# A change to a kernel

A Trainium2 kernel in Tile for eight cores. Each change is traced through the code before it is run; then its result is given, and at the end why.

## The inputs

From the reference program:

~~~python
D_MODEL = 2048
BATCH = 1
SEQ = 256
DEPTH = 1
GDN_HEADS = 8
GDN_HEAD_DIM = 128
GDN_WIDTH = GDN_HEADS * GDN_HEAD_DIM
CONV_WIDTH = 4
GDN_CHUNK = 64
MOBA_HEADS = 8
MOBA_HEAD_DIM = 128
MOBA_WIDTH = MOBA_HEADS * MOBA_HEAD_DIM
MOBA_BLOCK = 256
MOBA_TOPK = 3
MOBA_QCHUNK = 128
NORM_EPS = 1e-6
NEG_INF = -1e30
SPLITS = (3 * GDN_WIDTH, GDN_WIDTH, GDN_HEADS, GDN_HEADS, 3 * MOBA_WIDTH, MOBA_WIDTH, D_MODEL, D_MODEL)
IN_WIDTH = 3 * GDN_WIDTH + GDN_WIDTH + 2 * GDN_HEADS + 3 * MOBA_WIDTH + MOBA_WIDTH + 2 * D_MODEL
kernel_name = "hybrid_gdn_moba_gated_merge"
_drawn_inputs = setup_float32
def setup_float32(seed: int = 0) -> dict:
    key = jax.random.key(0)
    ks = jax.random.split(key, 12)
    f32 = jnp.float32
    x = jax.random.normal(ks[0], (BATCH, SEQ, D_MODEL), f32)
    pre_norm_w = 1.0 + 0.05 * jax.random.normal(ks[1], (DEPTH, D_MODEL), f32)
    w_in = jax.random.normal(ks[2], (DEPTH, D_MODEL, IN_WIDTH), f32) * (D_MODEL ** -0.5)
    conv_w = jax.random.normal(ks[3], (DEPTH, CONV_WIDTH, 3 * GDN_WIDTH), f32) * (CONV_WIDTH ** -0.5)
    a_log = jnp.log(jax.random.uniform(ks[4], (DEPTH, GDN_HEADS), f32, minval=1.0, maxval=16.0))
    dt = jnp.exp(jax.random.uniform(ks[5], (DEPTH, GDN_HEADS), f32, minval=np.log(1e-3), maxval=np.log(1e-1)))
    dt_bias = dt + jnp.log(-jnp.expm1(-dt))
    gdn_norm_w = 1.0 + 0.05 * jax.random.normal(ks[6], (DEPTH, GDN_HEAD_DIM), f32)
    w_branch_a = jax.random.normal(ks[7], (DEPTH, GDN_WIDTH, D_MODEL), f32) * (GDN_WIDTH ** -0.5)
    w_branch_b = jax.random.normal(ks[8], (DEPTH, MOBA_WIDTH, D_MODEL), f32) * (MOBA_WIDTH ** -0.5)
    w_out = jax.random.normal(ks[9], (DEPTH, D_MODEL, D_MODEL), f32) * (D_MODEL ** -0.5)
    post_norm_w = 1.0 + 0.05 * jax.random.normal(ks[10], (DEPTH, D_MODEL), f32)
    return {"x": x, "pre_norm_w": pre_norm_w, "w_in": w_in, "conv_w": conv_w, "a_log": a_log,
            "dt_bias": dt_bias, "gdn_norm_w": gdn_norm_w, "w_branch_a": w_branch_a,
            "w_branch_b": w_branch_b, "w_out": w_out, "post_norm_w": post_norm_w}
def setup_float32(seed=0):
    import zlib
    import numpy as np
    out = dict(_drawn_inputs(seed))
    spreads = {}
    factors = {}
    for name, (base, spread) in spreads.items():
        noise = np.random.default_rng([zlib.crc32(name.encode()), seed]).standard_normal(out[name].shape)
        drawn = base * np.exp(spread * noise) if base else spread * noise
        out[name] = __import__('jax').numpy.asarray(drawn.astype(out[name].dtype))
    for name, factor in factors.items():
        out[name] = (out[name] * factor).astype(out[name].dtype)
    return out
def setup_inputs():
    return {k: jnp.asarray(v).astype(jnp.bfloat16) for k, v in setup_float32(0).items()}
~~~

## The kernel

This version passes the check below.

~~~python
from concourse import mybir
import concourse.bass as bass
from concourse.libnrt import (
    TRN2_NUM_CORES_PER_NODE as NODE,
    PhysicalAddress,
    get_dma_mask_from_physical,
    logical_to_physical_core_id,
)
from concourse.kernels.custom_comms.operand import DstId, remote_transfer
ALU = mybir.AluOpType
ACTF = mybir.ActivationFunctionType
AX = mybir.AxisListType
BF = mybir.dt.bfloat16
F32 = mybir.dt.float32
F16 = mybir.dt.float16
SYNC = mybir.DependencyInfo(mybir.DependencyClass.Sync, mybir.DependencyReason.DATA)
NEG = -1e30
EPS = 1e-6
MESH = ("core_a", "core_b", "hbm")
def input_shard_spec():
    return {
        "w_branch_a": (None, None, MESH),
        "w_branch_b": (None, None, MESH),
        "w_out": (None, None, MESH),
        "post_norm_w": (None, MESH),
        "a_log": (None, MESH),
        "dt_bias": (None, MESH),
    }
def pair_plan(node_id_4):
    phys = [logical_to_physical_core_id(lg, node_id_4, trn_type="TRN2") for lg in range(NODE)]
    out = {}
    for lg, ps in enumerate(phys):
        taken, writes = 0, []
        for pd in phys[lg - lg % 2:lg - lg % 2 + 2]:
            free = get_dma_mask_from_physical(ps, pd) & ~taken
            mine = [e for e in range(16) if free >> e & 1][:8]
            assert len(mine) == 8
            m = sum(1 << e for e in mine)
            taken |= m
            writes.append((pd, m))
        out[ps] = (lg % 2, writes)
    return out
def root_plan(node_id_4):
    phys = [logical_to_physical_core_id(lg, node_id_4, trn_type="TRN2") for lg in range(NODE)]
    out = {}
    for lg, ps in enumerate(phys):
        pd = phys[lg - lg % 8]
        free = get_dma_mask_from_physical(ps, pd)
        mine = [e for e in range(16) if free >> e & 1][:8]
        assert len(mine) == 8
        out[ps] = (lg % 8, pd, sum(1 << e for e in mine))
    return out
def kernel(tc, ins, outs):
    nc = tc.nc
    x = ins["x"][0]
    w_in = ins["w_in"][0].rearrange("(k p) c -> p k c", p=128)
    groups = [list(range(8))]
    pairs = [pair_plan(i) for i in range(2)]
    roots = [root_plan(i) for i in range(2)]
    n_arms = NODE if pairs[0] == pairs[1] and roots[0] == roots[1] else 4 * NODE
    with tc.sbuf_pool(name="sb", bufs=1) as sb, tc.psum_pool(name="ps", bufs=1) as ps, tc.manual_schedule():
        mixer(tc, nc, ins, outs, x, w_in, groups, pairs, roots, n_arms, sb, ps)
def mixer(tc, nc, ins, outs, x, w_in, groups, pairs, roots, n_arms, sb, ps):
    def T(shape, dt, name, **kw):
        return sb.tile(shape, dt, name=name, **kw)
    BUFS = {"tr": 1, "pj": 3, "g": 4}
    def P(shape, tag, name, dt=F32):
        return ps.tile(shape, dt, name=name, tag=tag, bufs=BUFS[tag])
    flying = []
    def load(out, in_, depth=3, eng=nc.sync):
        d = eng.dma_start(out=out, in_=in_)
        if len(flying) >= depth:
            e = flying[-depth]
            tc.add_manual_dep(d.ins, e.ins.name, SYNC, reason="DMA turn")
        flying.append(d)
        return d
    nc.scalar.preload_act_table_set("natural_log_exp_and_others")
    prow = T([16, 128], BF, "prow")
    nc.scalar.dma_start(out=prow[:], in_=ins["pre_norm_w"][0].rearrange("(k p) -> k p", p=128))
    xt = T([128, 2, 2048], BF, "xt")
    xr = x.rearrange("(t p) d -> p t d", p=128)
    def load_x(c, eng):
        load(xt[:, :, c * 512:(c + 1) * 512], xr[:, :, c * 512:(c + 1) * 512], 8, eng)
    load_x(0, nc.sync)
    load_x(1, nc.sync)
    load_x(2, nc.sync)
    load_x(3, nc.sync)
    pid = nc.sync.partition_id()
    par = pid % 2
    pc0 = (pid // 2) * 256
    W = {}
    quarters = [(4 * q, 4) for q in range(4)]
    def load_w(name, col, parts, depth=3):
        if name not in W:
            W[name] = T([128, 16, 256], BF, name)
        for k, n in parts:
            load(W[name][:, k:k + n, :], w_in[:, k:k + n, bass.ds(col, 256)], depth)
    load_w("w1", pc0 + 1024 + par * 1024, ((0, 2), (2, 2), (4, 3), (7, 3), (10, 3), (13, 3)), 8)
    wba = T([128, 16, 16], BF, "wba")
    load(wba[:], w_in[:, :, 4096:4112], 8)
    sc2 = T([128, 2], BF, "sc2")
    nc.sync.dma_start(out=sc2[:, 0:1], in_=ins["a_log"][:, :].to_broadcast([128, 1]))
    nc.sync.dma_start(out=sc2[:, 1:2], in_=ins["dt_bias"][:, :].to_broadcast([128, 1]))
    load_w("w2", pc0 + par * 3072, quarters, 5)
    load_w("w3", pc0 + 4112 + par * 1024, quarters)
    load_w("w4", pc0 + 4112 + 2048 + par * 1024, quarters)
    load_w("wga", pid * 256 + 8208, quarters)
    wa = T([128, 8, 256], BF, "wa")
    war = ins["w_branch_a"][0].rearrange("(h p) c -> p h c", p=128)
    wb = T([128, 8, 256], BF, "wb")
    wbr = ins["w_branch_b"][0].rearrange("(h p) c -> p h c", p=128)
    load_w("wgb", pid * 256 + 8208 + 2048, quarters)
    for h in range(2):
        load(wa[:, 4 * h:4 * h + 4, :], war[:, 4 * h:4 * h + 4, :])
    for h in range(2):
        load(wb[:, 4 * h:4 * h + 4, :], wbr[:, 4 * h:4 * h + 4, :])
    wo = T([128, 16, 256], BF, "wo")
    wor = ins["w_out"][0].rearrange("(h p) c -> p h c", p=128)
    for h in range(4):
        load(wo[:, h * 4:(h + 1) * 4, :], wor[:, h * 4:(h + 1) * 4, :])
    pnw = T([128, 256], BF, "pnw")
    load(pnw[:], ins["post_norm_w"][:, :].to_broadcast([128, 256]))
    ones_b = T([128, 128], BF, "ones_b")
    nc.gpsimd.memset(ones_b[:], 1.0)
    identb = T([128, 128], BF, "identb")
    nc.gpsimd.affine_select(out=identb[:], in_=ones_b[:], pattern=[[-1, 128]], compare_op=ALU.is_equal,
                            fill=0.0, base=0, channel_multiplier=1)
    ones_f = T([128, 128], F32, "ones_f")
    nc.vector.memset(ones_f[:], 1.0)
    zb = T([128, 128], BF, "zb")
    nc.vector.memset(zb[:], 0.0)
    half_p = T([128, 2], F32, "half_p")
    nc.vector.memset(half_p[:], 0.5)
    half_n = T([128, 2], F32, "half_n")
    nc.vector.memset(half_n[:], -0.5)
    eps2 = T([128, 2], F32, "eps2")
    nc.vector.memset(eps2[:], EPS)
    rows = T([16, 128], BF, "rows")
    nc.vector.memset(rows[:], 0.0)
    rec = [T([128, 2, 260], BF, f"rec{i}") for i in range(4)]
    nc.vector.memset(rec[0][:, :, 0:4], 0.0)
    nc.vector.memset(rec[1][:, :, 0:4], 0.0)
    ev_a = T([128, 8, 256], BF, "ev_a")
    ev_b = T([128, 8, 256], BF, "ev_b")
    ev_m = T([128, 8, 256], BF, "ev_m")
    ev_n = [T([128, 8, 128], BF, f"ev_n{t}") for t in range(2)]
    ev_y = [T([128, 17, 65], F32, f"ev_y{c}") for c in range(2)]
    for e in ev_y:
        nc.vector.memset(e[:, 0:16, :], 0.0)
        nc.vector.memset(e[:, 16:17, :], 4 * EPS)
    pid_v = nc.vector.partition_id()
    warm = P([128, 128], "g", "warm")
    for i in range(19):
        nc.tensor.matmul(warm[:], lhsT=identb[:], rhs=identb[:], start=(i == 0), stop=(i == 18))
    pid_p = nc.gpsimd.partition_id()
    for s in (1, 2, 0):
        nc.gpsimd.dma_start(out=rows[4 * s:4 * s + 4, :],
                            in_=ins["conv_w"][0][:, bass.ds(pid_p * 128 + s * 1024, 128)])
    nc.gpsimd.dma_start(out=rows[12:13, :], in_=ins["gdn_norm_w"][:, :])
    cc_cm = tc.collective(replica_groups=groups, sems=13,
                          shared_outs=[r[:] for r in (*rec, ev_a, ev_b, ev_m, *ev_n, *ev_y)])
    cc = cc_cm.__enter__()
    tri_b = T([128, 128], BF, "tri_b")
    nc.gpsimd.affine_select(out=tri_b[:], in_=ones_b[:], pattern=[[1, 128]], compare_op=ALU.is_ge,
                            fill=0.0, base=0, channel_multiplier=-1)
    m_incl = T([128, 128], BF, "m_incl")
    nc.gpsimd.affine_select(out=m_incl[:], in_=zb[:], pattern=[[-1, 128]], compare_op=ALU.is_ge,
                            fill=NEG, base=0, channel_multiplier=1)
    tri_s = T([128, 128], F32, "tri_s")
    nc.gpsimd.affine_select(out=tri_s[:], in_=ones_f[:], pattern=[[1, 128]], compare_op=ALU.is_gt,
                            fill=0.0, base=0, channel_multiplier=-1)
    bd = T([128, 128], BF, "bd")
    bv = bd[:].rearrange("p (n b) -> p n b", b=16)
    nc.gpsimd.affine_select(out=bv, in_=ones_b[:].rearrange("p (n b) -> p n b", b=16), pattern=[[-16, 8], [0, 16]],
                            compare_op=ALU.is_ge, fill=0.0, base=0, channel_multiplier=1)
    nc.gpsimd.affine_select(out=bv, in_=bv, pattern=[[16, 8], [0, 16]],
                            compare_op=ALU.is_ge, fill=0.0, base=15, channel_multiplier=-1)
    bdc = T([128, 128], BF, "bdc")
    nc.gpsimd.tensor_tensor(bdc[:], ones_b[:], bd[:], ALU.subtract)
    identh = T([128, 128], F16, "identh")
    nc.gpsimd.tensor_copy(identh[:], identb[:])
    pcol = T([128, 16], F32, "pcol")
    ssx = T([128, 3, 2], F32, "ssx")
    junk = T([128, 1024], BF, "junk")
    hT = T([128, 16, 256], BF, "hT")
    def turn(c):
        pt = P([128, 4, 256], "g", f"pt{c}", BF)
        for k in range(4):
            for t in range(2):
                nc.tensor.transpose(pt[:, k, t * 128:(t + 1) * 128],
                                    xt[:, t, (4 * c + k) * 128:(4 * c + k + 1) * 128], identb[:])
        for k in range(4):
            nc.vector.tensor_scalar(hT[:, 4 * c + k, :], pt[:, k, :], pcol[:, 4 * c + k:4 * c + k + 1], None,
                                    op0=ALU.mult)
        if c != 2:
            c0 = min(c, 2)
            for t in range(2):
                nc.scalar.activation(junk[:, 0:(c + 1 - c0) * 512], xt[:, t, c0 * 512:(c + 1) * 512], ACTF.Square,
                                     scale=2048 ** -0.5, accum_out=ssx[:, c0, t:t + 1])
    first = {}
    def sec0(k0, n):
        for j in range(2):
            if j not in first:
                first[j] = P([128, 256], "pj", f"pp0{j}")
            for k in range(k0, k0 + n):
                nc.tensor.matmul(first[j][:], lhsT=W["w1"][:, k, j * 128:(j + 1) * 128], rhs=hT[:, k, :],
                                 start=(k == 0), stop=(k == 15))
    ps_r = P([128, 16], "pj", "ps_r", BF)
    nc.tensor.transpose(ps_r[:], prow[:], identb[0:16, 0:16])
    nc.vector.tensor_copy(pcol[:], ps_r[:])
    turn(0)
    turn(1)
    turn(2)
    turn(3)
    ms = T([128, 2], F32, "ms")
    ms0 = T([128, 2], F32, "ms0")
    nc.gpsimd.tensor_tensor(ms0[:], ssx[:, 0, :], eps2[:], ALU.add)
    ms1 = T([128, 2], F32, "ms1")
    nc.gpsimd.tensor_tensor(ms1[:], ssx[:, 1, :], ms0[:], ALU.add)
    rstd = T([128, 2], F32, "rstd")
    lnm = T([128, 2], F32, "lnm")
    for t in range(2):
        nc.scalar.activation(lnm[:, t:t + 1], ssx[:, 2, t:t + 1], ACTF.Ln, bias=ms1[:, t:t + 1])
    rhl = T([128, 2, 2], BF, "rhl")
    nc.scalar.activation(rhl[:, 0, :], lnm[:], ACTF.Exp, scale=-0.5)
    nc.scalar.activation(rstd[:], lnm[:], ACTF.Exp, scale=-0.5)
    nc.gpsimd.tensor_tensor(rhl[:, 1, :], rstd[:], rhl[:, 0, :], ALU.subtract)
    sec0(0, 2)
    sec0(2, 2)
    sec0(4, 3)
    sec0(7, 3)
    sec0(10, 3)
    ps_c = P([128, 16], "g", "ps_c", BF)
    nc.tensor.transpose(ps_c[:], rows[:], identb[0:16, 0:16])
    ccol = T([128, 16], F32, "ccol")
    nc.vector.tensor_copy(ccol[:], ps_c[:])
    hw = T([128, 1], F32, "hw")
    nc.vector.tensor_scalar(hw[:], ccol[:, 12:13], 0.5, None, op0=ALU.mult)
    ps_rb = P([128, 256], "g", "ps_rb")
    for t in range(2):
        for i in range(2):
            nc.tensor.matmul(ps_rb[:, t * 128:(t + 1) * 128], lhsT=rhl[:, i, t:t + 1].to_broadcast([128, 128]),
                             rhs=identb[:], start=(i == 0), stop=(i == 1))
    rbc = T([128, 256], F32, "rbc")
    nc.scalar.copy(rbc[:], ps_rb[:])
    sec0(13, 3)
    negA = T([128, 1], F32, "negA")
    nc.scalar.activation(negA[:], sc2[:, 0:1], ACTF.Exp)
    sec = [T([128, 2, 256], BF, f"sec{i}") for i in range(4)]
    def swap(i):
        for arm in tc.SwitchCoreId([mybir.EngineType.Pool], n=n_arms):
            me, writes = pairs[arm.node_id_4 & 1][arm.pa.phys]
            tr = []
            for j, (dst, mask) in enumerate(writes):
                pa = PhysicalAddress.from_phys(dst)
                tr.append(remote_transfer(dst_ids=[DstId(rid=pa.rid, pnc=pa.pnc)], dma_engine_mask=mask,
                                          remote_sem=cc.sems[i].sem, src=sec[i][:, j, :],
                                          dst=rec[i][:, me, 4:260]))
            cc.remote_dma_fused(tr)
        cc.wait_inc(cc.sems[i], 16, acquire=[rec[i][:]])
    def gather(i, dst, src):
        inc = cc.remote_dma_broadcast_einops(dst[:], src[:], remote_sem=cc.sems[i], repeat="R p f -> S p R f")
        cc.wait_inc(cc.sems[i], inc, acquire=[dst[:]])
    for j in range(2):
        nc.vector.tensor_tensor(sec[0][:, j, :], first[j][:], rbc[:], ALU.mult)
    swap(0)
    tga = T([128, 2, 256], F32, "tga")
    tgb = T([128, 2, 256], F32, "tgb")
    def stream():
        pq = [P([128, 256], "pj", f"pp1{j}") for j in range(2)]
        for k in range(16):
            for j in range(2):
                nc.tensor.matmul(pq[j][:], lhsT=W["w2"][:, k, j * 128:(j + 1) * 128], rhs=hT[:, k, :],
                                 start=(k == 0), stop=(k == 15))
                if k == 15:
                    raw = T([128, 256], F32, f"raw{j}")
                    nc.scalar.copy(raw[:], pq[j][:])
                    nc.gpsimd.tensor_tensor(sec[1][:, j, :], raw[:], rbc[:], ALU.mult)
                    if j == 1:
                        swap(1)
                yield 1
        for i, w in ((2, "w3"), (3, "w4")):
            for j in range(2):
                p = P([128, 256], "pj", f"pp{i}{j}")
                for k in range(16):
                    nc.tensor.matmul(p[:], lhsT=W[w][:, k, j * 128:(j + 1) * 128], rhs=hT[:, k, :],
                                     start=(k == 0), stop=(k == 15))
                    if k == 15:
                        nc.vector.tensor_tensor(sec[i][:, j, :], p[:], rbc[:], ALU.mult)
                        if j == 1:
                            swap(i)
                    yield 1
        for c in range(2):
            p = P([128, 256], "pj", f"pga{c}")
            for k in range(16):
                nc.tensor.matmul(p[:], lhsT=W["wga"][:, k, c * 128:(c + 1) * 128], rhs=hT[:, k, :],
                                 start=(k == 0), stop=(k == 15))
                if k == 15:
                    g = T([128, 256], F32, f"gga{c}")
                    nc.vector.tensor_tensor(g[:], p[:], rbc[:], ALU.mult)
                    nc.scalar.activation(tga[:, c, :], g[:], ACTF.Tanh, scale=0.5)
                yield 1
        for t, c in ((0, 0), (0, 1), (1, 0), (1, 1)):
            sl = slice(t * 128, (t + 1) * 128)
            if (t, c) != (0, 1):
                p = P([128, 2, 128], "pj", f"pgb{t}{c}")
            for k in range(16):
                nc.tensor.matmul(p[:, c, :], lhsT=W["wgb"][:, k, c * 128:(c + 1) * 128], rhs=hT[:, k, sl],
                                 start=(k == 0), stop=(k == 15))
                if k == 15 and (t, c) != (0, 0):
                    cs = slice(0, 2) if t == 0 else slice(c, c + 1)
                    n = cs.stop - cs.start
                    g = T([128, n, 128], F32, f"ggb{t}{c}")
                    nc.vector.tensor_tensor(g[:], p[:, cs, :], rbc[:, sl].unsqueeze(1).to_broadcast([128, n, 128]),
                                            ALU.mult)
                    nc.scalar.activation(tgb[:, cs, sl], g[:], ACTF.Tanh, scale=0.5)
                yield 0.5
    held = []
    left = stream()
    count = [0]
    def fill(n):
        goal = count[0] + n
        while count[0] < goal:
            done = next(left, 0)
            if not done:
                break
            count[0] += done
    def flush():
        while held:
            held.pop(0)()
    def fill_to(n):
        fill(n - count[0])
    def conv_pool(xp, s, name):
        r = None
        for j in range(4):
            m = T([128, 256], F32, f"cm{j}_{name}")
            nc.gpsimd.tensor_scalar(m[:], xp[:, 1 + j:257 + j], ccol[:, 4 * s + j:4 * s + j + 1], 1.0,
                                    op0=ALU.mult, op1=ALU.mult)
            if r is not None:
                a = T([128, 256], F32, f"ca{j}_{name}")
                nc.gpsimd.tensor_tensor(a[:], r[:], m[:], ALU.add)
                m = a
            r = m
        return r
    ps_ba = P([128, 2, 16], "g", "ps_ba")
    for t in range(2):
        for k in range(16):
            nc.tensor.matmul(ps_ba[:, t, :], lhsT=hT[:, k, t * 128:(t + 1) * 128], rhs=wba[:, k, :],
                             start=(k == 0), stop=(k == 15))
    dtb = T([128, 1], F32, "dtb")
    nc.vector.tensor_copy(dtb[:], sc2[:, 1:2])
    ba = T([128, 2, 16], F32, "ba")
    for t in range(2):
        nc.vector.tensor_scalar(ba[:, t, :], ps_ba[:, t, :], rstd[:, t:t + 1], None, op0=ALU.mult)
    zg = T([128, 2], F32, "zg")
    nc.vector.tensor_scalar(zg[:], ba[:, :, bass.ds(pid_v + 8, 1)], dtb[:], None, op0=ALU.add)
    pcv = conv_pool(rec[0][:, 1, :], 2, "v")
    ck = [T([128, 256], F32, f"ck{j}") for j in range(4)]
    def tap(j):
        xp = rec[0][:, 0, 1 + j:257 + j]
        if j == 0:
            nc.vector.tensor_scalar(ck[0][:], xp, ccol[:, 4:5], None, op0=ALU.mult)
        else:
            nc.vector.scalar_tensor_tensor(ck[j][:], xp, ccol[:, 4 + j:5 + j], ck[j - 1][:], op0=ALU.mult, op1=ALU.add)
    tap(0)
    zz = T([128, 4], F32, "zz")
    nc.vector.scalar_tensor_tensor(zz[:, 0:2], zg[:], -1.0, zg[:], op0=ALU.mult, op1=ALU.min)
    nc.vector.tensor_scalar(zz[:, 2:4], ba[:, :, bass.ds(pid_v, 1)].rearrange("p a b -> p (a b)"), -1.0, None,
                            op0=ALU.mult)
    zexp = T([128, 4], F32, "zexp")
    nc.scalar.activation(zexp[:], zz[:], ACTF.Exp)
    zln = T([128, 4], F32, "zln")
    nc.scalar.activation(zln[:], zexp[:], ACTF.Ln, bias=1.0)
    nc.scalar.preload_act_table_set("exp_and_others")
    tap(1)
    tap(2)
    zsp = T([128, 2], F32, "zsp")
    nc.vector.scalar_tensor_tensor(zsp[:], zg[:], 0.0, zln[:, 0:2], op0=ALU.max, op1=ALU.add)
    tap(3)
    gcol = T([128, 2], F32, "gcol")
    nc.vector.tensor_scalar(gcol[:], zsp[:], negA[:], -1.0, op0=ALU.mult, op1=ALU.mult)
    ghl = T([128, 2, 2], BF, "ghl")
    nc.vector.tensor_copy(ghl[:, 0, :], gcol[:])
    nc.vector.tensor_tensor(ghl[:, 1, :], gcol[:], ghl[:, 0, :], ALU.subtract)
    beta = T([128, 2], F32, "beta")
    def silu2(pc, name):
        th = T([128, 256], F32, f"th_{name}")
        nc.scalar.activation(th[:], pc[:], ACTF.Tanh, scale=0.5)
        o = T([128, 256], BF, f"cs_{name}")
        nc.vector.scalar_tensor_tensor(o[:], th[:], 1.0, pc[:], op0=ALU.add, op1=ALU.mult)
        return o
    kT = silu2(ck[3], "k")
    nc.scalar.activation(beta[:], zln[:, 2:4], ACTF.Exp, scale=-1.0)
    sqk = T([128, 256], BF, "sqk")
    nc.scalar.activation(sqk[:], kT[:], ACTF.Square)
    fill(30)
    ps_gc = P([128, 2], "g", "ps_gc")
    for i in range(2):
        nc.tensor.matmul(ps_gc[:], lhsT=tri_b[:], rhs=ghl[:, i, :], start=(i == 0), stop=(i == 1))
    gc = T([128, 2], F32, "gc")
    nc.vector.tensor_copy(gc[:], ps_gc[:])
    pd = P([128, 2, 128], "g", "pd")
    for t in range(2):
        for i in range(2):
            nc.tensor.matmul(pd[:, t, :], lhsT=ghl[:, i, t:t + 1].to_broadcast([128, 128]), rhs=tri_b[:],
                             start=(i == 0), stop=(i == 1))
    dm = T([128, 2, 128], F32, "dm")
    for t in range(2):
        nc.vector.tensor_scalar(dm[:, t, :], pd[:, t, :], gc[:, t:t + 1], 0.0, op0=ALU.subtract, op1=ALU.min)
    de = T([128, 2, 128], F32, "de")
    nc.scalar.activation(de[:], dm[:], ACTF.Exp)
    eg1 = T([128, 1], F32, "eg1")
    nc.scalar.activation(eg1[:], gc[:, 1:2], ACTF.Exp)
    egb = T([128, 128], F32, "egb")
    nc.scalar.activation(egb[:], pd[:, 1, :], ACTF.Exp)
    fill(6)
    ps_sk = P([128, 2], "g", "ps_sk")
    for t in range(2):
        nc.tensor.matmul(ps_sk[:, t:t + 1], lhsT=sqk[:, t * 128:(t + 1) * 128], rhs=ones_b[:, 0:1],
                         start=True, stop=True)
    ssk = T([128, 2], F32, "ssk")
    nc.vector.tensor_scalar(ssk[:], ps_sk[:], 4 * EPS, None, op0=ALU.add)
    rk2 = T([128, 2], F32, "rk2")
    nc.vector.reciprocal(rk2[:], ssk[:])
    cc_ = T([128, 2], F32, "cc_")
    nc.vector.tensor_tensor(cc_[:], rk2[:], beta[:], ALU.mult)
    dd = T([128, 2, 2, 128], F32, "dd")
    nc.vector.tensor_tensor(dd[:, :, 0, :], de[:], tri_s[:].unsqueeze(1).to_broadcast([128, 2, 128]), ALU.mult)
    nk = T([128, 2], F32, "nk")
    nc.gpsimd.tensor_tensor(nk[:], ssk[:], half_p[:], ALU.pow)
    LT = T([128, 2, 128], F16, "LT")
    pg = [P([128, 128], "g", f"pg{t}") for t in range(2)]
    for t in range(2):
        nc.tensor.matmul(pg[t][:], lhsT=kT[:, t * 128:(t + 1) * 128], rhs=kT[:, t * 128:(t + 1) * 128],
                         start=True, stop=True)
        nc.vector.scalar_tensor_tensor(LT[:, t, :], pg[t][:], cc_[:, t:t + 1], dd[:, t, 0, :],
                                       op0=ALU.mult, op1=ALU.mult)
    nc.gpsimd.tensor_tensor(dd[:, :, 1, :], de[:], tri_b[:].unsqueeze(1).to_broadcast([128, 2, 128]), ALU.mult)
    fill(12)
    def bc2(m):
        return m[:].unsqueeze(1).to_broadcast([128, 2, 128])
    pl = P([128, 2, 128], "tr", "pl", F16)
    for t in range(2):
        nc.tensor.transpose(pl[:, t, :], LT[:, t, :], identh[:])
        if t == 0:
            fill(1)
    p1T = T([128, 2, 128], F16, "p1T")
    nc.vector.tensor_tensor(p1T[:], LT[:], bc2(bd), ALU.mult)
    p1 = T([128, 2, 128], F16, "p1")
    nc.vector.tensor_tensor(p1[:], pl[:], bc2(bd), ALU.mult)
    flush()
    fill(6)
    tt0 = T([128, 2, 128], F16, "tt0")
    nN = T([128, 2, 128], F16, "nN")
    cur = [(p1[:, t, :], p1T[:, t, :]) for t in range(2)]
    tt = [tt0[:, t, :] for t in range(2)]
    rhs = [T([128, 128], BF, "rhs0"), T([128, 256], BF, "rhs1")]
    kd0 = T([128, 128], BF, "kd0")
    nkh = T([128, 2], F32, "nkh")
    def power(step):
        nxt = list(cur)
        if step < 3:
            n = 2 if step < 2 else 1
            for t in range(2):
                a, aT = cur[t]
                pp = P([128, 2, 128], "g", f"pw{step}{t}")
                nc.tensor.matmul(pp[:, 0, :], lhsT=aT, rhs=a, start=True, stop=True)
                if n == 2:
                    nc.tensor.matmul(pp[:, 1, :], lhsT=a, rhs=aT, start=True, stop=True)
                o = T([128, 2, 128], F16, f"po{step}{t}")
                nc.scalar.copy(o[:, 0:n, :], pp[:, 0:n, :])
                nxt[t] = (o[:, 0, :], o[:, 1, :])
        if step > 0:
            for t in range(2):
                pp = P([128, 128], "g", f"tw{step}{t}")
                nc.tensor.matmul(pp[:], lhsT=cur[t][0], rhs=tt[t], start=True, stop=True)
                o = T([128, 128], F16, f"to{step}{t}")
                nc.vector.tensor_tensor(o[:], pp[:], tt[t], ALU.add)
                tt[t] = o[:]
        cur[:] = nxt
    power(0)
    nc.vector.tensor_tensor(tt0[:], bc2(identh), p1T[:], ALU.subtract)
    nc.vector.tensor_tensor(nN[:], pl[:], bc2(bdc), ALU.mult)
    nc.vector.tensor_scalar(nkh[:], nk[:], 0.5, None, op0=ALU.mult)
    kcd = T([128, 1], F32, "kcd")
    nc.vector.tensor_tensor(kcd[:], de[:, 0, 127:128], cc_[:, 0:1], ALU.mult)
    def qx(j):
        return rec[1][:, 0, 1 + j:257 + j]
    cq = [T([128, 256], F32, f"cq{j}") for j in range(6)]
    for j in (2, 3):
        nc.gpsimd.tensor_scalar(cq[j][:], qx(j), ccol[:, j:j + 1], 1.0, op0=ALU.mult, op1=ALU.mult)
    nc.gpsimd.tensor_tensor(cq[4][:], cq[2][:], cq[3][:], ALU.add)
    th_v = T([128, 256], F32, "th_v")
    nc.scalar.activation(th_v[:], pcv[:], ACTF.Tanh, scale=0.5)
    fill(5)
    power(1)
    vT = T([128, 256], BF, "vT")
    nc.vector.scalar_tensor_tensor(vT[:], th_v[:], 1.0, pcv[:], op0=ALU.add, op1=ALU.mult)
    nc.vector.tensor_scalar(cq[0][:], qx(0), ccol[:, 0:1], None, op0=ALU.mult)
    pk = P([128, 2, 128], "tr", "pk", BF)
    for t in range(2):
        nc.tensor.transpose(pk[:, t, :], kT[:, t * 128:(t + 1) * 128], identb[:])
    nc.scalar.activation(kd0[:], pk[:, 0, :], ACTF.Copy, scale=kcd[:])
    nc.scalar.activation(rhs[1][:, 128:256], pk[:, 1, :], ACTF.Copy, scale=eg1[:])
    fill(4)
    power(2)
    nc.vector.scalar_tensor_tensor(cq[1][:], qx(1), ccol[:, 1:2], cq[0][:], op0=ALU.mult, op1=ALU.add)
    fill(2)
    pv = P([128, 2, 128], "tr", "pv", BF)
    for t in range(2):
        nc.tensor.transpose(pv[:, t, :], vT[:, t * 128:(t + 1) * 128], identb[:])
    for t in range(2):
        nc.scalar.activation(rhs[t][:, 0:128], pv[:, t, :], ACTF.Copy, scale=nkh[:, t:t + 1])
    fill(4)
    power(3)
    pcq = cq[5]
    nc.vector.tensor_tensor(pcq[:], cq[1][:], cq[4][:], ALU.add)
    fill(5)
    xs, ys = [], []
    for t in range(2):
        px = P([128, 2, 128], "g", f"px{t}")
        nc.tensor.matmul(px[:, 0, :], lhsT=tt[t], rhs=nN[:, t, :], start=True, stop=True)
        nc.tensor.matmul(px[:, 1, :], lhsT=nN[:, t, :], rhs=tt[t], start=True, stop=True)
        xn = T([128, 2, 128], F16, f"xn{t}")
        nc.scalar.activation(xn[:], px[:], ACTF.Copy, scale=-1.0)
        xs.append(xn)
    for t in range(2):
        n = 128 * (t + 1)
        py0 = P([128, n], "g", f"py0{t}")
        nc.tensor.matmul(py0[:], lhsT=tt[t], rhs=rhs[t][:], start=True, stop=True)
        y0 = T([128, n], BF, f"y0{t}")
        nc.scalar.copy(y0[:], py0[:])
        ys.append(y0)
    def apply(name, t, mT, y):
        n = 128 * (t + 1)
        p = P([128, n], "g", f"pa_{name}{t}")
        nc.tensor.matmul(p[:], lhsT=mT, rhs=y[:], start=True, stop=True)
        o = T([128, n], BF, f"{name}{t}")
        nc.vector.tensor_tensor(o[:], p[:], y[:], ALU.add)
        return o
    fill(3)
    x2 = []
    for t in range(2):
        xn = xs[t]
        p2 = P([128, 2, 128], "g", f"p2{t}")
        nc.tensor.matmul(p2[:, 0, :], lhsT=xn[:, 1, :], rhs=xn[:, 0, :], start=True, stop=True)
        nc.tensor.matmul(p2[:, 1, :], lhsT=xn[:, 0, :], rhs=xn[:, 1, :], start=True, stop=True)
        o = T([128, 2, 128], F16, f"x2{t}")
        nc.scalar.copy(o[:], p2[:])
        x2.append(o)
    for t in range(2):
        ys[t] = apply("y1", t, xs[t][:, 1, :], ys[t])
        if t == 0:
            fill(1)
    qT = silu2(pcq, "q")
    sqq = T([128, 256], BF, "sqq")
    nc.scalar.activation(sqq[:], qT[:], ACTF.Square)
    fill(2)
    x4 = []
    for t in range(2):
        p4 = P([128, 128], "g", f"p4{t}")
        nc.tensor.matmul(p4[:], lhsT=x2[t][:, 0, :], rhs=x2[t][:, 1, :], start=True, stop=True)
        o = T([128, 128], F16, f"x4{t}")
        nc.scalar.copy(o[:], p4[:])
        x4.append(o)
        if t == 0:
            fill(0)
    fill(0)
    for t in range(2):
        ys[t] = apply("y2", t, x2[t][:, 1, :], ys[t])
        if t == 0:
            fill(1)
    qg1 = T([128, 128], F32, "qg1")
    nc.gpsimd.tensor_tensor(qg1[:], qT[:, 128:256], egb[:], ALU.mult)
    zc = rec[1][:, 1, 4:260]
    tz = T([128, 256], F32, "tz")
    nc.scalar.activation(tz[:], zc, ACTF.Tanh, scale=0.5)
    zw = T([128, 256], F32, "zw")
    nc.scalar.activation(zw[:], zc, ACTF.Copy, scale=hw[:])
    gzb = T([128, 256], BF, "gzb")
    nc.vector.scalar_tensor_tensor(gzb[:], tz[:], 1.0, zw[:], op0=ALU.add, op1=ALU.mult)
    fill(7)
    us = []
    for t in range(2):
        n = 128 * (t + 1)
        p = P([128, n], "g", f"pa_u{t}")
        nc.tensor.matmul(p[:], lhsT=x4[t][:], rhs=ys[t][:], start=True, stop=True)
        o = T([128, n], BF, f"uu{t}")
        nc.vector.tensor_tensor(o[:], p[:], ys[t][:], ALU.add)
        us.append(o)
        if t == 0:
            fill(1)
    u0, uw1 = us
    AT = T([128, 2, 128], BF, "AT")
    for t in range(2):
        pa = P([128, 128], "g", f"pa{t}")
        nc.tensor.matmul(pa[:], lhsT=kT[:, t * 128:(t + 1) * 128], rhs=qT[:, t * 128:(t + 1) * 128],
                         start=True, stop=True)
        nc.vector.scalar_tensor_tensor(AT[:, t, :], pa[:], cc_[:, t:t + 1], dd[:, t, 1, :],
                                       op0=ALU.mult, op1=ALU.mult)
    ps_sq = P([128, 2], "tr", "ps_sq")
    for t in range(2):
        nc.tensor.matmul(ps_sq[:, t:t + 1], lhsT=sqq[:, t * 128:(t + 1) * 128], rhs=ones_b[:, 0:1],
                         start=True, stop=True)
    eq = T([128, 2], F32, "eq")
    nc.vector.tensor_scalar(eq[:], ps_sq[:], 4 * EPS, EPS * 128, op0=ALU.add, op1=ALU.mult)
    fill(8)
    pS = P([128, 128], "g", "pS")
    nc.tensor.matmul(pS[:], lhsT=kd0[:], rhs=u0[:], start=True, stop=True)
    S1 = T([128, 128], BF, "S1")
    nc.scalar.copy(S1[:], pS[:])
    ss_o = T([128, 2], F32, "ss_o")
    fill(4)
    po = [P([128, 128], "g", f"po_{t}") for t in range(2)]
    nc.tensor.matmul(po[0][:], lhsT=AT[:, 0, :], rhs=u0[:], start=True, stop=True)
    nc.scalar.activation(junk[:, 0:128], po[0][:], ACTF.Square, accum_out=ss_o[:, 0:1])
    fill(0)
    pm = P([128, 128], "g", "pm")
    nc.tensor.matmul(pm[:], lhsT=uw1[:, 128:256], rhs=AT[:, 1, :], start=True, stop=True)
    pT1 = T([128, 128], BF, "pT1")
    nc.vector.tensor_tensor(pT1[:], qg1[:], pm[:], ALU.subtract)
    fill(5)
    nc.tensor.matmul(po[1][:], lhsT=AT[:, 1, :], rhs=uw1[:, 0:128], start=True, stop=False)
    nc.tensor.matmul(po[1][:], lhsT=pT1[:], rhs=S1[:], start=False, stop=True)
    nc.scalar.activation(junk[:, 0:128], po[1][:], ACTF.Square, accum_out=ss_o[:, 1:2])
    mo_ = T([128, 2], F32, "mo_")
    nc.vector.scalar_tensor_tensor(mo_[:], ss_o[:], 1.0 / 128, eq[:], op0=ALU.mult, op1=ALU.add)
    ro = T([128, 2], F32, "ro")
    nc.gpsimd.tensor_tensor(ro[:], mo_[:], half_n[:], ALU.pow)
    fill(0)
    mq = rec[2][:, 0, 4:260]
    mk = rec[2][:, 1, 4:260]
    scale = 128 ** -0.5
    pqs = []
    for t in range(2):
        n = 128 * (t + 1)
        pq = P([128, n], "g", f"pq{t}")
        for c in range(t + 1):
            nc.tensor.matmul(pq[:, c * 128:(c + 1) * 128], lhsT=mq[:, t * 128:(t + 1) * 128],
                             rhs=mk[:, c * 128:(c + 1) * 128], start=True, stop=(c < t))
        nc.tensor.matmul(pq[:, t * 128:n], lhsT=identb[:], rhs=m_incl[:], start=False, stop=True)
        pqs.append(pq)
    pr = []
    for t in range(2):
        n = 128 * (t + 1)
        pq = pqs[t]
        mx = T([128, 1], F32, f"mx{t}")
        nc.vector.reduce_max(mx[:], pq[:], axis=AX.X)
        nmx = T([128, 1], F32, f"nmx{t}")
        nc.vector.tensor_scalar(nmx[:], mx[:], -scale, None, op0=ALU.mult)
        pe = T([128, n], F32, f"pe{t}")
        sm = T([128, 1], F32, f"sm{t}")
        nc.scalar.activation(pe[:], pq[:], ACTF.Exp, bias=nmx[:], scale=scale, accum_out=sm[:])
        pr.append((pe, sm))
    fill_to(96)
    mz = rec[3][:, 1, 4:260]
    tmz = T([128, 256], F32, "tmz")
    nc.scalar.activation(tmz[:], mz, ACTF.Tanh, scale=0.5)
    oa = T([128, 2, 128], BF, "oa")
    for t in range(2):
        nc.vector.tensor_scalar(oa[:, t, :], po[t][:], ro[:, t:t + 1], None, op0=ALU.mult)
    pbs = []
    for t in range(2):
        pe, sm = pr[t]
        rs = T([128, 1], F32, f"rs{t}")
        nc.vector.reciprocal(rs[:], sm[:])
        pb = T([128, 128 * (t + 1)], BF, f"pb{t}")
        pbs.append((pb, pe, rs))
    nc.vector.tensor_scalar(pbs[0][0][:], pbs[0][1][:], pbs[0][2][:], None, op0=ALU.mult)
    fill(12)
    poT = P([128, 256], "tr", "poT", BF)
    for t in range(2):
        nc.tensor.transpose(poT[:, t * 128:(t + 1) * 128], oa[:, t, :], identb[:])
    oaT = T([128, 256], BF, "oaT")
    nc.vector.tensor_tensor(oaT[:], poT[:], gzb[:], ALU.mult)
    gather(5, ev_a, oaT)
    nc.vector.tensor_scalar(pbs[1][0][:], pbs[1][1][:], pbs[1][2][:], None, op0=ALU.mult)
    pbs = [p[0] for p in pbs]
    tmz2 = T([128, 256], F32, "tmz2")
    nc.vector.tensor_scalar(tmz2[:], tmz[:], 0.5, 0.5, op0=ALU.mult, op1=ALU.add)
    sz = T([128, 256], F32, "sz")
    nc.gpsimd.tensor_tensor(sz[:], tmz2[:], mz, ALU.mult)
    mv = T([128, 2, 128], BF, "mv")
    fill(5)
    pmv = P([128, 2, 128], "g", "pmv", BF)
    for t in range(2):
        nc.tensor.transpose(pmv[:, t, :], rec[3][:, 0, 4 + t * 128:132 + t * 128], identb[:])
    nc.scalar.copy(mv[:], pmv[:])
    fill(0)
    ppt = P([128, 3, 128], "tr", "ppt", BF)
    nc.tensor.transpose(ppt[:, 0, :], pbs[0][:], identb[:])
    nc.tensor.transpose(ppt[:, 1, :], pbs[1][:, 0:128], identb[:])
    nc.tensor.transpose(ppt[:, 2, :], pbs[1][:, 128:256], identb[:])
    pts = T([128, 3, 128], BF, "pts")
    nc.scalar.copy(pts[:], ppt[:])
    fill(6)
    pob = P([128, 256], "g", "pob")
    nc.tensor.matmul(pob[:, 0:128], lhsT=mv[:, 0, :], rhs=pts[:, 0, :], start=True, stop=True)
    nc.tensor.matmul(pob[:, 128:256], lhsT=mv[:, 0, :], rhs=pts[:, 1, :], start=True, stop=False)
    nc.tensor.matmul(pob[:, 128:256], lhsT=mv[:, 1, :], rhs=pts[:, 2, :], start=False, stop=True)
    obT = T([128, 256], BF, "obT")
    nc.vector.tensor_tensor(obT[:], pob[:], sz[:], ALU.mult)
    gather(4, ev_b, obT)
    fill_to(144)
    fa = T([128, 2, 256], F32, "fa")
    def branch_a(t):
        sl = slice(t * 128, (t + 1) * 128)
        pa_ = P([128, 2, 128], "g", f"pua{t}")
        for c in range(2):
            for h in range(8):
                nc.tensor.matmul(pa_[:, c, :], lhsT=wa[:, h, c * 128:(c + 1) * 128], rhs=ev_a[:, h, sl],
                                 start=(h == 0), stop=(h == 7))
        nc.vector.scalar_tensor_tensor(fa[:, :, sl], tga[:, :, sl], 1.0, pa_[:], op0=ALU.add, op1=ALU.mult)
    def merge(slot, dst, t, cs):
        sl = slice(t * 128, (t + 1) * 128)
        n = cs.stop - cs.start
        pb_ = P([128, n, 128], "g", f"pub{slot}")
        for c in range(n):
            for h in range(8):
                nc.tensor.matmul(pb_[:, c, :], lhsT=wb[:, h, (cs.start + c) * 128:(cs.start + c + 1) * 128],
                                 rhs=ev_b[:, h, sl], start=(h == 0), stop=(h == 7))
        f = T([128, n, 128], F32, f"fb{slot}")
        nc.vector.scalar_tensor_tensor(f[:], tgb[:, cs, sl], 1.0, pb_[:], op0=ALU.add, op1=ALU.mult)
        mT = T([128, n * 128], BF, f"mT{slot}")
        nc.vector.tensor_tensor(mT[:].rearrange("p (c i) -> p c i", c=n), fa[:, cs, sl], f[:], ALU.add)
        gather(slot, dst, mT)
    branch_a(0)
    fill_to(147)
    merge(6, ev_m, 0, slice(0, 2))
    branch_a(1)
    fill_to(152)
    merge(7, ev_n[0], 1, slice(0, 1))
    fill_to(160)
    merge(10, ev_n[1], 1, slice(1, 2))
    nc.scalar.preload_act_table_set("sqrt_and_others")
    yb = [T([128, 2, 65], F32, f"yb{t}") for t in range(2)]
    def out_mm(p, t, c, cols):
        for r in range(8):
            m = ev_m[:, r, c * 128:(c + 1) * 128] if t == 0 else ev_n[c][:, r, :]
            nc.tensor.matmul(p[:], lhsT=m, rhs=wo[:, 2 * r + c, cols],
                             start=(c == 0 and r == 0), stop=(c == 1 and r == 7))
    def out_part(p, t, h):
        nc.scalar.activation(junk[:, h * 128:(h + 1) * 128], p[:], ACTF.Square, scale=2048 ** -0.5,
                             accum_out=yb[t][:, h, 64:65])
        nc.vector.tensor_tensor(yb[t][:, h, 0:64].bitcast(BF), p[:], pnw[:, h * 128:(h + 1) * 128], ALU.mult)
    def send(t):
        for arm in tc.SwitchCoreId([mybir.EngineType.Pool], n=n_arms):
            me, dst, mask = roots[arm.node_id_4 & 1][arm.pa.phys]
            pa = PhysicalAddress.from_phys(dst)
            for h in range(2):
                sem = cc.sems[(8, 9, 11, 12)[2 * t + h]]
                cc.remote_dma_fused([remote_transfer(
                    dst_ids=[DstId(rid=pa.rid, pnc=pa.pnc)], dma_engine_mask=mask, remote_sem=sem.sem,
                    src=yb[t][:, h:h + 1, :], dst=ev_y[t][:, 2 * me + h:2 * me + h + 1, :])])
                if me == 0:
                    cc.wait_inc(sem, 64, acquire=[ev_y[t][:]])
    def sum_y(t):
        sy = T([128, 1], F32, f"sy{t}")
        nc.vector.tensor_reduce(sy[:], ev_y[t][:, :, 64:65].rearrange("p a b -> p (a b)"),
                                axis=AX.X, op=ALU.add)
        return sy
    for t in range(2):
        for h in range(2):
            p = P([128, 128], "g", f"py{t}{h}")
            for c in range(2):
                out_mm(p, t, c, slice(h * 128, (h + 1) * 128))
            if (t, h) == (1, 1):
                sy0 = sum_y(0)
            out_part(p, t, h)
        send(t)
    out_r = outs[0][0].rearrange("(t p) d -> p t d", p=128)
    pf = {}
    PE_COLS = {(0, 2): 512, (0, 3): 512, (1, 2): 512, (1, 3): 256}
    for t in range(2):
        for c in (2, 3):
            pf[t, c] = P([128, 512], "pj" if (t, c) == (1, 3) else "g" if c == 2 or t == 1 else "tr", f"pf{t}{c}")
            n = PE_COLS[t, c]
            nc.tensor.matmul(pf[t, c][:, 0:n], lhsT=identb[:], rhs=xt[:, t, c * 512:c * 512 + n],
                             start=True, stop=False)
    ry = [T([128, 1], F32, f"ry{t}") for t in range(2)]
    dgy = [T([128, 128], BF, f"dgy{t}") for t in range(2)]
    ot = [T([128, 2048], BF, f"ot{t}") for t in range(2)]
    def root_y(t, sy):
        qy = T([128, 1], F32, f"qy{t}")
        nc.scalar.activation(qy[:], sy[:], ACTF.Sqrt)
        nc.vector.reciprocal(ry[t][:], qy[:])
        nc.vector.tensor_scalar(dgy[t][:], identb[:], ry[t][:], None, op0=ALU.mult)
    def split(ap):
        return ap.rearrange("p (a b) -> p a b", b=128)
    def y_of(t, c0, n):
        return ev_y[t][:, c0 // 128:(c0 + n) // 128, 0:64].bitcast(BF)
    def by_dve(t, c0, n):
        nc.vector.scalar_tensor_tensor(split(ot[t][:, c0:c0 + n]), y_of(t, c0, n), ry[t][:],
                                       split(xt[:, t, c0:c0 + n]), op0=ALU.mult, op1=ALU.add)
    def by_pool(t, c0, n):
        tmp = T([128, n], F32, f"tmp{t}{c0}")
        nc.gpsimd.tensor_scalar(split(tmp[:]), y_of(t, c0, n), ry[t][:], 1.0, op0=ALU.mult, op1=ALU.mult)
        nc.gpsimd.tensor_tensor(ot[t][:, c0:c0 + n], tmp[:], xt[:, t, c0:c0 + n], ALU.add)
    def pe_part(t, c):
        n = PE_COLS[t, c]
        nc.tensor.matmul(split(pf[t, c][:, 0:n]), lhsT=dgy[t][:], rhs=y_of(t, c * 512, n), start=False, stop=True)
    def act_part(t, c):
        n = PE_COLS[t, c]
        nc.scalar.copy(ot[t][:, c * 512:c * 512 + n], pf[t, c][:, 0:n])
    def store(t, c, n=1, eng=nc.sync):
        eng.dma_start(out=out_r[:, t, c * 512:(c + n) * 512], in_=ot[t][:, c * 512:(c + n) * 512])
    root_y(0, sy0)
    pe_part(0, 2)
    pe_part(0, 3)
    by_dve(0, 0, 512)
    by_pool(0, 768, 256)
    store(0, 0)
    by_dve(0, 512, 256)
    act_part(0, 2)
    store(0, 1)
    store(0, 2)
    sy1 = sum_y(1)
    root_y(1, sy1)
    act_part(0, 3)
    store(0, 3)
    by_pool(1, 1792, 256)
    pe_part(1, 2)
    pe_part(1, 3)
    by_dve(1, 0, 512)
    act_part(1, 2)
    store(1, 0)
    store(1, 2)
    act_part(1, 3)
    by_dve(1, 512, 512)
    store(1, 1)
    store(1, 3)
    cc_cm.__exit__(None, None, None)
~~~

## The check

Each version is built for the chip and then run in the instruction-level simulator with its race detector on. The run must end, and the outputs must be finite and agree with the reference within bounds. A version can fail by a data race, a semaphore race, a deadlock, NaN or inf, wrong values, a read of memory that it has not written, or a refusal by the build. The simulator fills memory that was never written with NaN and refuses most reads of bytes that still belong to an earlier tile. Tile gives a tile its slot at its first write; tiles of one tag take their slots in the order in which the code first writes them, while other ready work may be reordered; a deadlock over slots is found when the kernel is built.

## Change 1, to the kernel above

~~~diff
--- before.py
+++ after.py
@@ -734,6 +734,7 @@
     merge(10, ev_n[1], 1, slice(1, 2))
     nc.scalar.preload_act_table_set("sqrt_and_others")
     yb = [T([128, 2, 65], F32, f"yb{t}") for t in range(2)]
+    tst = [T([128, 2], F32, f"tst{t}") for t in range(2)]
     def out_mm(p, t, c, cols):
         for r in range(8):
             m = ev_m[:, r, c * 128:(c + 1) * 128] if t == 0 else ev_n[c][:, r, :]
@@ -741,7 +742,7 @@
                              start=(c == 0 and r == 0), stop=(c == 1 and r == 7))
     def out_part(p, t, h):
         nc.scalar.activation(junk[:, h * 128:(h + 1) * 128], p[:], ACTF.Square, scale=2048 ** -0.5,
-                             accum_out=yb[t][:, h, 64:65])
+                             accum_out=tst[t][:, h:h + 1])
         nc.vector.tensor_tensor(yb[t][:, h, 0:64].bitcast(BF), p[:], pnw[:, h * 128:(h + 1) * 128], ALU.mult)
     def send(t):
         for arm in tc.SwitchCoreId([mybir.EngineType.Pool], n=n_arms):
~~~

### Trace

1. The hunks in order.
   - Hunk 1 adds `tst = [T([128, 2], F32, f"tst{t}") for t in range(2)]`: two SBUF tiles of 8 bytes per partition, in pool `sb`, each under its own name.
   - Hunk 2 moves the `accum_out` of the Square in `out_part` from `yb[t][:, h, 64:65]` to `tst[t][:, h:h + 1]`. No PSUM tag, semaphore or loop changes.

2. Legality of the new operand. `tst[t][:, h:h + 1]` is a [128, 1] F32 slice in SBUF, starting at byte 0 or 4 of the row, so it is aligned to 4. The kernel already uses the same form in `accum_out=ss_o[:, 0:1]`, with `ss_o` [128, 2] F32. The engine is ScalarE, which writes SBUF. Growth is two small tiles, so a space sum can be skipped. The operand is legal.

3. Who reads `tst`? After `out_part`, `send(t)` uses `src=yb[t][:, h:h + 1, :]`, `sum_y` reads `ev_y[t][:, :, 64:65]`, and `root_y` reads `sy`. None names `tst`. The sum of squares is therefore written to a tile that nothing consumes. An unread tile is no fault in itself; the question passes to the bytes it used to fill.

4. Who writes `yb[t][:, h, 64:65]` now? `yb` is created by `T([128, 2, 65], F32, f"yb{t}")` with no memset. The remaining writer is `nc.vector.tensor_tensor(yb[t][:, h, 0:64].bitcast(BF), p[:], pnw[...], ALU.mult)`. The slice 0:64 of F32 seen as BF is 128 elements, bytes 0 to 255 of a 260-byte row. Column 64, bytes 256 to 259, has no writer.
   - t=0, h=0: bytes 0–255 written, 256–259 not.
   - t=0, h=1: bytes 260–515 written, 516–519 not.
   - t=1, h=0 and h=1: the same two holes in `yb1`.

5. Does the transfer include the hole? `src=yb[t][:, h:h + 1, :]` takes all 65 columns, and `dst=ev_y[t][:, 2 * me + h:2 * me + h + 1, :]` receives all 65. So on the first trip, t=0, h=0, each core's remote DMA reads bytes 256–259 of every partition of `yb0`, which were never written. Could an earlier tile have left them finite? Pool `sb` has bufs=1, every `T` call has its own name, hence its own tag, and no slot of `yb` is shared with an earlier tile in the printed lines. The bytes hold the simulator's NaN fill.

6. Does the memset of `ev_y` rescue it? `nc.vector.memset(e[:, 0:16, :], 0.0)` covers the receiving tile on each core, not the source. The arriving 65 columns overwrite column 64 of row `2 * me + h`; on the root, me runs 0 to 7 and rows 0 to 15 are all replaced. Row 16 keeps `4 * EPS`. So it does not rescue the value.

7. What would follow if the source read were let through? `sum_y(0)` reads 17 values, 16 of them NaN, on the root. This is the later form of the same fault. The check refuses reads of bytes of an earlier tile and fills unwritten memory with NaN. Whether a DMA's unwritten source is reported at the read or only through its values is the open point between G and E.

8. Ordering. `send(t)` still depends on the VectorE write of `yb[t]`. The ScalarE write left the set of accesses to `yb`, and with it that dependency; nothing reads `tst`, so no race follows from that. Both engines read the same PSUM tile `p`, as before: accesses to one bank of a PSUM tile are serialized across engines, and the release of `p`'s slot still waits on both accessors. Four "g" slots take the four `py` tiles in written order.

9. Semaphores. `cc.wait_inc(sem, 64, ...)` follows eight cores' transfers for each of 8, 9, 11 and 12. Byte counts, masks and semaphores of the transfers are untouched, so the waits are met as before. No deadlock arises.

10. Weighing. One fault, certain on every schedule: column 64 of `yb` has no writer, yet `send` reads it. It is met first at the remote DMA of t=0, h=0, before any NaN could reach `sum_y`. A tile partly written and then read whole is a read of memory never written; the NaN read by `sum_y` would be its consequence if the copy itself passed unreported. The check lists a read of unwritten memory as a failure of its own, so the forecast is that read, with NaN the second possibility.

Verdict before the run: it reads memory that it has not written, or goes out of bounds (chance of passing: 2 in 100).

### Result

The version read memory that it had not written, or went out of bounds.

~~~text
concourse.bass_interp.WorkerFailure: Worker process crashed during simulation: 1 (exit code 1), 3 (exit code 1), 4 (exit code 1), 5 (exit code 1)
Worker 1 raised RuntimeError: Attempt to read data for sbuf tensor yb0_3142 (id: 190) accessed memory that's partially uninitialized
(The other workers' errors are in this exception's `raised`, and on stderr.)
~~~

## Trying a fix

Steps 4 and 5 found this fault: worker 1's `yb0_3142` (id 190) is `yb0`, and "partially uninitialized" fits column 64. The other workers' errors are not shown. The sum in `tst` must reach that column before `send`; a copy in `out_part` supplies all four halves and keeps the new tile.

~~~diff
--- before.py
+++ after.py
@@ -745,4 +745,5 @@
                              accum_out=tst[t][:, h:h + 1])
         nc.vector.tensor_tensor(yb[t][:, h, 0:64].bitcast(BF), p[:], pnw[:, h * 128:(h + 1) * 128], ALU.mult)
+        nc.vector.tensor_copy(yb[t][:, h, 64:65], tst[t][:, h:h + 1])
     def send(t):
         for arm in tc.SwitchCoreId([mybir.EngineType.Pool], n=n_arms):
~~~

The product fills columns 0 to 63 and the copy fills column 64, so each transfer of 65 columns reads only written bytes. The copy moves one F32 value per partition unchanged. Tile orders it after the ScalarE write of `tst` and before the DMA in `send`. It adds four VectorE instructions but no PSUM tile and no remote semaphore. The product and the copy both precede `send`, so no wait cycle forms; a second hidden fault is unlikely. Chance of passing: 96 in 100.

The patched version passed the check.

The run confirms that the copy into column 64 gives `send` a fully written source, and that the outputs agree within bounds; the patched version was not run on a chip. It cures the fault and keeps `tst`. It gives up the direct path: each half's sum now passes through one more VectorE instruction before its transfer. A ScalarE copy at the same place would also fill the column.

## Why change 1 failed

The deciding rule comes from the check's text: a read of memory that the version has not written is a failure, and the message shows that the source of a remote transfer counts as such a read, even when only 4 of its 260 bytes per partition are unwritten. In the first kernel, `accum_out=yb[t][:, h, 64:65]` filled the column.

A chip would be harmed too (not run): by the code, leftover bytes would stand in for the sums that `sum_y` adds, so `ry` would be wrong.

The trace in hindsight. Steps 4 and 5 decided it and hold: the holes in `yb` and a transfer that includes them. Step 5's "hence its own tag" rests on how `sb.tile` names tags, which the printed lines do not show; the message speaks of uninitialized memory, not of another tile. The failing run settles the doubt of steps 7 and 10: the source read itself is reported. The h=0 of step 10 stays likely, since the message names the tile of t=0 and no half. The trace named no second fault, and the patched version showed none.

To carry over. When a result is redirected out of a tile that a transfer sends whole, list the remaining writers column by column against the transfer's source slice, and look for a reader of the new destination.
